# A change to a kernel

A Trainium2 kernel in raw Bass. Each change is traced through the code before it is run; then its result is given, and at the end why.

## The inputs

From the reference program:

~~~python
D_MODEL = 1024
BATCH = 1
SEQ = 256
DEPTH = 1
ATTN_HEADS = 8
ATTN_KV_HEADS = 2
ATTN_GROUP = ATTN_HEADS // ATTN_KV_HEADS
ATTN_HEAD_DIM = 64
ATTN_WIDTH = ATTN_HEADS * ATTN_HEAD_DIM
KV_WIDTH = ATTN_KV_HEADS * ATTN_HEAD_DIM
WINDOW = 128
ATTN_BLOCK = 128
HGRN_HEADS = 4
HGRN_DK = 128
HGRN_DV = 128
HGRN_WIDTH = HGRN_HEADS * HGRN_DK
HGRN_V_WIDTH = HGRN_HEADS * HGRN_DV
HGRN_CHUNK = 32
N_BRANCHES = 2
IN_WIDTH = ATTN_WIDTH + 2 * KV_WIDTH + 2 * HGRN_WIDTH + 2 * HGRN_V_WIDTH + N_BRANCHES * D_MODEL
PEER_HEADS = 8
PEER_N_KEYS = 128
PEER_N_EXPERTS = PEER_N_KEYS * PEER_N_KEYS
PEER_KEY_DIM = 128
PEER_TOPK = 16
PEER_TOKEN_BLOCK = 128
EPS = 1e-6
MASK_VALUE = -1e30
N_MEM = 256
D_MIX = D_MODEL
D_A = D_MIX // 4
D_B = D_MIX // 4
D_C = D_MIX // 2
H_A = 4
H_B = 4
H_C = 4
DH_A = D_A // H_A
DH_B = D_B // H_B
DH_C = D_C // H_C
CHUNK = 128
CONV_B = 31
CONV_C = 4
CONV_F = 3
N_XHEADS = 4
DH_X = D_MODEL // N_XHEADS
D_FF = ((8 * D_MODEL // 3 + 255) // 256) * 256
def setup_inputs(seed=0):
    out = dict(first_inputs(seed))
    for name, value in second_inputs(seed + 1).items():
        if name != "x":
            out[name + "_2"] = value
    return out
def setup_inputs(seed=0):
    import zlib
    import numpy as np
    out = dict(_drawn_inputs(seed))
    spreads = {}
    factors = {'hgrn_lb_logits': 3.351,
     'norm_mix_g_2': 2.989,
     'b_igate_2': 64.0,
     'ln_a_g_2': 8.0,
     'ln_a_b_2': 8.0,
     'conv_b_b_2': 4.061,
     'gn_b_g_2': 8.0,
     'gn_b_b_2': 8.0,
     'conv_c_b_2': 3.574,
     'hn_c_g_2': 7.824,
     'skip_c_2': 8.0,
     'norm_x_g_2': 8.0,
     'norm_mem_g_2': 8.0,
     'norm_ffn_g_2': 11.962,
     'conv_f_b_2': 17.227,
     'final_g_2': 7.844}
    for name, (base, spread) in spreads.items():
        noise = np.random.default_rng([zlib.crc32(name.encode()), seed]).standard_normal(out[name].shape)
        drawn = base * np.exp(spread * noise) if base else spread * noise
        out[name] = __import__('jax').numpy.asarray(drawn.astype(out[name].dtype))
    for name, factor in factors.items():
        out[name] = (out[name] * factor).astype(out[name].dtype)
    return out
~~~

## The kernel

This version passes the check below. Parts that the changes do not touch are left out, as marked.

~~~python
from contextlib import ExitStack
import numpy as np
import concourse.bass as bass
from concourse import mybir
ALU = mybir.AluOpType
ACT = mybir.ActivationFunctionType
F32 = mybir.dt.float32
F32R = mybir.dt.float32r
BF16 = mybir.dt.bfloat16
F16 = mybir.dt.float16
U32 = mybir.dt.uint32
I32 = mybir.dt.int32
AX = mybir.AxisListType.X
P = 128
D = 1024
T = 256
TB = 2
KD = D // P
DFF = 2816
EPS = 1e-6
LN_EPS = 1e-5
NEG = -1e30
UNIT = 1024
NRAW = 4
NSPL = 3
OB = 8
OP = OB // 2
GATE_UP = 2.0 ** 15
NG = 32
NJ = P // NG
NPK = P // NJ
TD = T - NG
NGRP = TD // OB
EARLY = 10
G_DENSE = 70
REP_AT = 51
DOT_AT = [55 + 3 * g // 2 for g in range(EARLY)] + [71 + 2 * (14 * g // 11) for g in range(NPK - EARLY)]
ACC_AT = [57 + 2 * g for g in range(NPK)]
MEM_AT = 81
GATHERS = {}
for _g, _u in enumerate(DOT_AT + [P + _n for _n in ACC_AT]):
    GATHERS.setdefault(_u - 5, []).append(_g)
STREAMS = [
# ... lines 44 to 65 left out
KEEP = [
# ... lines 67 to 72 left out
CON2 = [
    ("mean64", 128), ("mean128", 128), ("ones", 128), ("causal", 128), ("sel", 512), ("lng", 256), ("lnb", 256),
    ("wsT", 512), ("bs", 256), ("wgate", 288), ("cbw", 62), ("cbb", 2), ("gng", 2), ("gnb", 2), ("ccw", 16),
    ("ccb", 4), ("hng", 4), ("skip", 4), ("bi", 1), ("bf", 1),
]
def offsets(table):
    at, out = 0, {}
    for name, n in table:
        out[name] = (at, n)
        at += n
    return out, at
KOFF, NKEEP = offsets(KEEP)
NFIRST = KOFF["iota"][0]
OFF0, NCON0 = offsets(CON0)
OFF1, NCON1 = offsets(CON1)
OFF2, NCON2 = offsets(CON2)
BASE, NU = {}, 0
for _name, _k in STREAMS:
    BASE[_name] = NU
    NU += _k
def pair_table():
    stages = [
        ("w_in_t", 0, 18, 2, "ev_act"), ("w_in_g", 0, 16, 2, "ev_act"), ("w_ap", 0, 4, 1, "ev_dve"),
        ("w_hp", 0, 4, 1, "ev_dve"), ("w_pq", 0, 16, 2, "ev_act"), ("u", 0, 128, 2, "ev_act"),
        ("w_xk", 0, 6, 2, "ev_act"), ("w2_t", 0, 8, 2, "ev_act"), ("w2_o", 0, 4, 2, "ev_act"),
        ("w2_v", 0, 2, 2, "ev_act"), ("w2_u", 0, 2, 2, "ev_act"), ("w_xk2", 0, 2, 2, "ev_act"),
        ("w_xq", 0, 8, 2, "ev_act"), ("w_up", 0, 44, 2, "ev_dve"),
    ]
    last, freed, first, n = [], [], {}, {"ev_act": 0, "ev_dve": 0}
    for name, a, b, size, by in stages:
        first[name] = len(last)
        for u in range(a, b, size):
            n[by] += 1
            last.append(BASE[name] + u + size - 1)
            freed.append((by, n[by]))
    return last, freed, first
PAIR_LAST, PAIR_FREED, PAIR = pair_table()
def on_pool(i):
    slot = i - 2
    z = slot - BASE["u"]
    if 0 <= z < 52:
        return True
    if slot == BASE["w_xk"] or i in (BASE["w_pq"] + 1, BASE["w_up"] + 1):
        return True
    return BASE["w2_t"] + 6 <= slot < BASE["w2_t"] + 14
def low_table():
    out, n = [], {"lo_dve": 0, "lo_pool": 0}
    for i in range(NU):
        by = "lo_pool" if on_pool(i) else "lo_dve"
        n[by] += 1
        out.append((by, n[by]))
    return out
LOW = low_table()
UNITS = [(name, i) for name, k in STREAMS for i in range(k)]
ACC0 = {name: i + 1 for i, name in enumerate(("w_out", "w2_out", "w_xo", "w_down"))}
ACC1 = {name: i + 1 for i, name in enumerate(("w_out", "w2_out", "w_xo", "w_down"))}
ACC2 = {name: i + 1 for i, name in enumerate(("w_out", "w_xo", "w_down"))}
PARTS = {0: 1, 3: 2, 4: 3}
SCALED = (0, 6, 10, 18, 26, 34)
SCALED0 = {1: 2, 5: 6}
B_TAPS = (2, 0, 0, 3, 6, 7, 7, 6)
U1_STEPS = (1,) * 13 + (2,)
SEMS = """
hi lo_dve lo_pool w acc0 acc1 acc2 ev_act ev_dve
n_sq n_sum n_rstd n_scaled n_scaled0 n_tr n_hi n_lo r_add r_part final half
sig lb_dve lb_act at_bias at_pe at_act at_dve hi_ev hg_pe hg_act hg_dve mg_sum mg_hi mg_lo
sc_pe sc_act rt_pe rt_act rt_dve g_og g_pe g_mul ca_hi ca_lo
wsT wg_hi wg_lo gr_pe gr_act gr_dve ma_pe ma_act ma_dve ma_pool mb_pe mb_act mb_dve mc_pe mc_act mc_dve
hd_pe hd_act hd_dve hd_pool mask xv_ev cr_pe cr_act cr_dve
ff_a ff_c ff_g ff_h ff_lo
own_act own_dve own_pool zeros x_sq hi_half lo_half lo_first f_xg f_xd f_act hd_mask
pk_idx pk_rep pk_used pk_act v_tile v_b v_sum v_tr
""".split()
class Own:
    def __init__(self, sem):
        self.sem, self.n = sem, 0
    def __call__(self, ins):
        self.n += 1
        return ins.then_inc(self.sem, 1)
class Side:
    def __init__(self):
        self.lists, self.marks = [[], [], [], []], set()
    def step(self, n=1):
        for _ in range(n):
            for z in self.lists:
                went = False
                while z and not went:
                    try:
                        next(z[0])
                        went = True
                    except StopIteration:
                        z.pop(0)
    def drain(self):
        while any(self.lists):
            self.step()
    def until(self, mark):
        while mark not in self.marks:
            self.step()
def build(nc, x, mem, wdram, keep_d, con0_d, con1_d, con2_d, keys_d, w2c_d, gf_d, gf2_d,
          gffn_d, utab, out):
    ctx = ExitStack()
    with ctx:
        def sb(name, n, dt=F32, c=ctx):
            return c.enter_context(nc.sbuf_tensor(name, [P, n], dt))
        def sem(name):
            return ctx.enter_context(nc.semaphore(name))
        banks = [ctx.enter_context(nc.psum_tensor(f"bank{i}", [P, 512], F32)) for i in range(8)]
        raw = [sb(f"raw{i}", UNIT) for i in range(NRAW)]
        whi = [sb(f"whi{i}", UNIT, F32R) for i in range(NSPL)]
# ... lines 182 to 217 left out
        def pick(tile, at, table):
            def f(name, a=0, b=None):
                o, n = table[name]
                return tile[:, at + o + a:at + o + (n if b is None else b)]
            return f
        def t3(ap, a):
            return ap.rearrange("p (a b) -> p a b", a=a)
        def t4(ap, a, b):
            return ap.rearrange("p (a b c) -> p a b c", a=a, b=b)
        def two(ap, n):
            return [t3(a, n) for a in ap]
        def sub(ap, a, b):
            return [z[:, a:b] for z in ap]
        def a1(at, n):
            return A1[:, at:at + n]
        def a2(at, n):
            return A2[:, at:at + n]
        at0 = NCON2 + D + 1536
        def a3(at, n):
            assert at0 + at + n <= 24576, (at, n)
            return A3[:, at0 + at:at0 + at + n]
        K_ = pick(keep, 0, KOFF)
# ... lines 240 to 278 left out
        AT = h_AT.rearrange("p (b h t) -> p b h t", b=2, h=4)
        hSv = h_S.rearrange("p (h n v) -> p h n v", h=4, n=8)
        hiv = hi_s.rearrange("p (b h v) -> p b h v", b=2, h=4)
        def att_views(blk):
            nk = P * (blk + 1)
            Sv = S_s[:, 0:8 * nk].rearrange("p (h s) -> p h s", h=8)
            Ev = S_e[:, 0:8 * nk].rearrange("p (h s) -> p h s", h=8)
            Bv = t3(bias8, 8)[:, :, 256 - nk:256]
            pTv = [pT[:, kv * 1024:kv * 1024 + nk * 4].rearrange("p (a h t) -> p a h t", a=blk + 1, h=4)
                   for kv in range(2)]
            return nk, Sv, Ev, Bv, pTv
# ... lines 290 to 309 left out
        def pk_slot(g):
            return g % 3 if g < EARLY else 3 + g % 3
        def pk_buf(g):
            return a2((26112, 27136, 16896, 28672, 29696, 30720)[pk_slot(g)], 1024)
        def pk_landed(g):
            return s_pick[pk_slot(g)], 16 * ((g if g < EARLY else g - EARLY) // 3 + 1)
        def both_cuts(n):
            z, o = (first_cut, n * T) if n < 2 else (hT, n % 8 * T)
            return t3(z[:, :], 2)[:, :, o:o + TD]
        def cut(part, n):
            return both_cuts(n)[:, part, :]
        v_banks = (0, 1, 2, 3, 5, 6, 4, 4)
        out_banks = ((7, 0), (1, 2))
        def v_cols(k):
            return 256 if k == KD - 1 else 0
# ... lines 325 to 367 left out
        def row_(i):
            return rows[0:4, i * T:i * T + T]
# ... lines 370 to 382 left out
        def gate_bank(half, g):
            return 7 if half else g % 4
        def W(i):
            return whi[i % NSPL][:, :], wlo[i % NSPL][:, :]
        def pe_program(e):
# ... lines 388 to 390 left out
            def use(b):
                if free[b]:
                    e.wait_ge(*free[b])
                free[b] = None
            def mm(o, l, r, st=True, sp_=True):
                return e.matmul(o, l, r, start=st, stop=sp_, skip_group_check=True)
            def three(o, a, b, start, stop):
                mm(o, a[0], b[0], start, False)
                mm(o, a[0], b[1], False, False)
                return mm(o, a[1], b[0], False, stop)
            def tr(o, i):
                k = i.shape[0]
                return e.transpose(o, i, ident[0:k, 0:k])
            def unit(i):
                by, n = LOW[i]
                e.wait_ge(s[by], n)
                return W(i)
            def spin(n, bk):
                use(bk)
                for _ in range(n):
                    mm(banks[bk][:, :], zero_b[:, :], zero_b[:, :].unsqueeze(1).to_broadcast([P, 4, P]))
# ... lines 412 to 425 left out
            def norm_tile(j, src, b, k):
                if k % 2 == 0:
                    if b == 0 and j in SCALED0:
                        e.wait_ge(s["n_scaled0"], SCALED0[j] + k // 2 + 1)
                    else:
                        e.wait_ge(s["n_scaled"], SCALED[j] + (4 * b if j not in SCALED0 else 0) + k // 2 + 1)
                o = (k // 4 * 2 + b) * P
                ins = tr(banks[k % 4][:, o:o + P], src[:, b * D + k * P:b * D + (k + 1) * P])
                if b:
                    ins.then_inc(s["n_tr"], 1)
            def first_head(src, spins):
                def tile(b, k):
                    if k % 2 == 0:
                        if b == 0 and k < 4:
                            e.wait_ge(s["n_scaled0"], k // 2 + 1)
                        else:
                            e.wait_ge(s["n_scaled"], k // 2 - 1 if b == 0 else 3 + k // 2)
                    o = (k // 4 * 2 + b) * P
                    ins = tr(banks[k % 4][:, o:o + P], src[:, b * D + k * P:b * D + (k + 1) * P])
                    if b:
                        ins.then_inc(s["n_tr"], 1)
# ... lines 447 to 455 left out
                wa, wb = (two(W(i), KD) for i in range(2))
                e.wait_ge(s["lo_dve"], 1)
                for k in range(KD):
                    e.wait_ge(s["n_lo"], k + 1)
                    if k < 4:
                        tile(1, k + 4)
                    if k == 4:
                        e.wait_ge(s["hi"], 1)
                        e.wait_ge(s["lo_half"], 1)
                    ins = three(banks[4][:, 0:256], [z[:, k, :] for z in wa], [z[:, k, :] for z in hTv], k == 0,
# ... lines 466 to 468 left out
                for k in range(KD):
                    if k == 4:
                        e.wait_ge(s["lo_dve"], 2)
                    ins = three(banks[4][:, 256:512], [z[:, k, :] for z in wb], [z[:, k, :] for z in hTv], k == 0,
                                k == KD - 1)
# ... lines 474 to 505 left out
            def normed(j):
                return lambda k: e.wait_ge(s["n_lo"], 8 * j + 2 * (k // 2) + 2) if k % 2 == 0 else None
# ... lines 508 to 533 left out
            def lin_A(u0, src, K, N, bks, ready, pair=True, split=None):
                per, nh = UNIT // N, N // 512
                def block(u, b, wv, half=None):
                    for kk in range(per):
                        k = u * per + kk
                        for h in range(nh) if half is None else (half,):
                            if k == 0:
                                use(bks[b * nh + h])
                            ins = three(banks[bks[b * nh + h]][:, :], [z[:, k, b * P:(b + 1) * P] for z in src],
                                        [z[:, kk, h * 512:(h + 1) * 512] for z in wv], k == 0, k == K - 1)
                    return ins
# ... lines 545 to 558 left out
                block(units - 2, 0, wa)
                block(units - 1, 0, wb).then_inc(s["acc0"], 1)
                if nh == 2:
                    block(units - 2, 1, wa, 0)
                    block(units - 1, 1, wb, 0).then_inc(s["acc1"], 1)
                    if split is not None:
                        for c in range(2):
# ... lines 566 to 574 left out
                            if not c:
                                ins.then_inc(s["acc2"], 1)
                        for i, (by, n) in enumerate((("r_add", 4 * split + 4), ("r_add", 4 * split + 2),
                                                     ("r_add", 4 * split + 3), ("r_part", PARTS[split]))):
# ... lines 579 to 586 left out
            def attention(blk):
                nk, Sv, Ev, Bv, pTv = att_views(blk)
                a0, d0 = (0, 4)[blk], (0, 8)[blk]
                e.wait_ge(s["ev_act"], 3)
                for h2 in range(4):
                    use(h2)
# ... lines 593 to 624 left out
            def hgrn_rec(n):
                b, r = n // 4, 32 * (n % 4)
                e.wait_ge(s["hg_act"], 7)
                e.wait_ge(s["hi_ev"], 2)
                use(n % 3)
                for h in range(4):
                    ins = mm(banks[n % 3][:, h * P:(h + 1) * P], kdT[r:r + 32, b, h, :], hiv[r:r + 32, b, h, :])
                ins.then_inc(s["hg_pe"], 1)
                free[n % 3] = (s["hg_dve"], 13 + n)
            def hgrn_inner(z):
                e.wait_ge(s["hg_dve"], 12)
                bk = (7, 3)[z]
                use(bk)
                for q in range(2):
                    for b in range(TB):
                        mm(banks[bk][:, q * T + b * P:q * T + (b + 1) * P], hiv[:, b, 2 * z + q, :], AT[:, b, 2 * z + q, :],
                           q == 0 and b == 0, False)
            def hgrn_out(n):
                e.wait_ge(s["hg_dve"], 12 + n)
                for z in range(2):
                    for q in range(2):
                        h = 2 * z + q
                        ins = mm(banks[(7, 3)[z]][:, q * T + n * 32:q * T + n * 32 + 32], hSv[:, h, n, :],
                                 q_s[:, h * T + n * 32:h * T + n * 32 + 32], False, n == 7)
                    if n == 7:
                        ins.then_inc(s["hg_pe"], 1)
# ... lines 651 to 702 left out
            def routing(b):
                for _ in range(29):
                    yield
                e.wait_ge(s["rt_dve"], 4 * b + 2)
                use(b)
                for q, z in enumerate([sel_i[0], sel_i[1], bex]):
                    ins = tr(banks[b][:, q * P:(q + 1) * P], z)
                ins.then_inc(s["rt_pe"], 1)
                free[b] = (s["rt_dve"], 4 * b + 3)
                yield
            def gates(half):
                o1 = t4(oh1[:, :], OP, P)
                o2 = og[:, :].rearrange("p (m j i r) -> p m j i r", m=OP, j=2, r=2)
                for g in range(NGRP):
                    G = NGRP * half + g
# ... lines 718 to 742 left out
            def bridge():
                yield
                yield
                yield
                yield
                norm_pe(3, scr3, spins=(0, 4))
                yield
# ... lines 750 to 802 left out
            def head_mask(j):
                use(2 + j)
                mm(banks[2 + j][:, :], identb, maskb, True, False)
                for h in (2 * j, 2 * j + 1):
                    ins = mm(banks[2 + j][:, (h % 2) * 256:(h % 2) * 256 + 256], C2("sel", h * P, (h + 1) * P)[0:4, :],
                             pm, False, h % 2 == 1)
                free[2 + j] = (s["hd_act"], 2 * j + 2)
                return ins
            def mask_mid():
                e.wait_ge(s["mask"], 2)
                head_mask(1).then_inc(s["hd_mask"], 1)
                yield
# ... lines 815 to 885 left out
            def cross_scores(h2, b):
                e.wait_ge(s["ev_act"], PAIR_FREED[PAIR["w_xq"] + 2 * h2 + 1][1])
                use(b)
                pb = t3(banks[b][:, :], 2)
                for q in range(2):
                    for k in range(2):
                        ins = mm(pb[:, q, :], qT2[:, 2 * (2 * h2 + q) + k, b * P:(b + 1) * P],
                                 kT2[:, 2 * (2 * h2 + q) + k, :], k == 0, k == 1)
                ins.then_inc(s["cr_pe"], 1)
                free[b] = (s["cr_act"], 6 * h2 + b + 1)
            def cross_mid(h2):
                cross_scores(h2, 0)
                yield
# ... lines 899 to 964 left out
            for b in range(TB):
                for g in range(4):
                    e.wait_ge(s["ev_act"], PAIR_FREED[PAIR["w_pq"] + 2 * g + 1][1])
                    use(g)
                    for q in range(4):
# ... lines 970 to 979 left out
            def down(n, w, k):
                bk, o = banks[v_banks[k]], v_cols(k) + NG
                h, l = (z[:, k, :] for z in w)
                two_cuts, one = both_cuts(n), cut(0, n)
                if k < 6:
                    mm(bk[:, o:o + 2 * TD], h, two_cuts, n == 0, False)
                    return mm(bk[:, o:o + TD], l, one, False, False)
                mm(bk[:, o:o + TD], h, one, n == 0 and k == 6, False)
                mm(bk[:, o:o + TD], h, cut(1, n), False, False)
                return mm(bk[:, o:o + TD], l, one, False, False)
            def turn(k):
                e.wait_ge(*((s["v_sum"], k + 1) if k < 6 else (s["v_b"], 7)))
                for b in range(TB):
                    bk = out_banks[k // 4][b]
                    if k % 4 == 0:
                        use(bk)
                    ins = tr(banks[bk][:, k % 4 * P:(k % 4 + 1) * P], vT[:, k, b * P:(b + 1) * P])
                ins.then_inc(s["v_tr"], 1)
# ... lines 998 to 1059 left out
            side.step()
            side.lists[2].append(mixer_a())
            lin_T(BASE["w2_u"], 2, hTv, KD)
            for i in range(2):
                bks = ((4, 5), (6, 7))[i]
                lin_A(BASE["w_xv"] + 4 * i, mT, KD, 512, bks, lambda k: None, False)
                for b in range(TB):
                    free[bks[b]] = (s["xv_ev"], 2 * i + b + 1)
            def mixed(k):
                j = k // 2
                side.until(("y_a", "y_b", "y_c0", "y_c1")[j])
                e.wait_ge(s[("ma_dve", "mb_dve", "hd_dve", "hd_dve")[j]], (8, 6, 15, 16)[j])
            lin_A(BASE["w2_out"], yT, KD, D, (4, 5, 6, 7), mixed)
            for i in range(4):
                free[4 + i] = (s["r_add"], 8 + i + 1)
            side.drain()
            def norm_x():
                norm_pe(4, xs2)
                yield
            side.lists[0].append(norm_x())
            lin_T(BASE["w_xk2"], 2, mT, KD)
            side.drain()
            side.lists[0].append(cross())
            lin_T(BASE["w_xq"], 8, hTv, KD, normed(4))
            def head_ready(k):
                h = k // 2
                side.until(f"o{h}")
                e.wait_ge(s["cr_dve"], 6 * (h // 2) + 5 + h % 2)
            lin_A(BASE["w_xo"], oT2, KD, D, (4, 5, 6, 7), head_ready, split=3)
            norm_head(5, xs, BASE["w_up"], (4, 1, 2))
            lin_T(BASE["w_up"] + 2, 42, hTv, KD)
            lin_A(BASE["w_down"], aF, 22, D, (0, 1, 2, 3), lambda k: e.wait_ge(s["ff_lo"], k + 1), split=4)
        def act_program(e):
            side = Side()
            pair = [0]
            own = Own(s["own_act"])
            def act(o, i, func, **kw):
                return e.activation(o, i, func, **kw)
            def hi(i):
                if i >= NU:
                    return
                e.wait_ge(s_raw[i % NRAW], 16 * (i // NRAW + 1))
                if i >= NSPL:
                    e.wait_ge(s["w"], i - NSPL + 1)
                act(W(i)[0], raw[i % NRAW][:, :], ACT.Copy).then_inc(s["hi"], 1)
            def squares(src, scratch, b, h):
                o = b * D + h * 512
                act(scratch[:, o:o + 512], src[:, o:o + 512], ACT.Square, scale=float(D ** -0.5),
                    accum_out=small[:, 4 * b + h:4 * b + h + 1]).then_inc(s["n_sq"], 1)
            def residual_squares(r, scratch, blocks=range(TB)):
                for b in blocks:
                    for h in range(2):
                        e.wait_ge(s["r_add"], 4 * r + 2 * b + h + 1)
                        squares(xres, scratch, b, h)
            def part_squares(r, scratch):
                for b, h, n in ((0, 0, 512), (0, 1, 512), (1, 0, 512), (1, 1, 256)):
                    if n == 512:
                        e.wait_ge(s["r_add"], 4 * r + 2 * b + h + 1)
                    else:
                        e.wait_ge(s["r_part"], PARTS[r])
                    o = b * D + h * 512
                    act(scratch[:, o:o + n], xres[:, o:o + n], ACT.Square, scale=float(D ** -0.5),
                        accum_out=small[:, 4 * b + h:4 * b + h + 1]).then_inc(s["n_sq"], 1)
            def scaled0(r, dst, n=4):
                e.wait_ge(s["n_rstd"], 2 * r + 1)
                for c in range(n):
                    act(dst[:, c * 256:c * 256 + 256], xres[:, c * 256:c * 256 + 256], ACT.Copy, scale=small[:, 2:3]
                        ).then_inc(s["n_scaled0"], 1)
            def norm_hi_tiles(j, gname, tiles=range(KD)):
                for k in tiles:
                    e.wait_ge(s["n_tr"], 8 * j + k + 1)
                    o = k // 4 * 256
                    act(hTv[0][:, k, :], banks[k % 4][:, o:o + 256], ACT.Copy, scale=K_(gname, k, k + 1)
                        ).then_inc(s["n_hi"], 1)
            def norm_hi(j, gname, dst, k2, bks=(0, 1, 2, 3)):
                e.wait_ge(s["n_tr"], 8 * j + (4 + k2 + 1 if j != 2 else 2 * k2 + 2))
                for kk in range(2):
                    k = 2 * k2 + kk
                    act(dst[0][:, k, :], banks[bks[k2]][:, kk * 256:(kk + 1) * 256], ACT.Copy,
                        scale=K_(gname, k, k + 1)).then_inc(s["n_hi"], 1)
            def lin_T(u0, units, evict, after=None, per=1, steps=(1,)):
                for u in range(units):
                    i = u0 + u
                    hi(i + 2)
                    if (u + 1) * per % 2 == 0:
                        q = pair[0]
                        e.wait_ge(s["w"], i + 1)
                        evict((u + 1) * per - 2, t3(banks[4 + q % 3][:, :], 2))
                        pair[0] += 1
                    if after:
                        after(u)
                    side.step(steps[(i + 1) % len(steps)])
            def lin_A(u0, units, per=1, ready=None, hold=False, pair=True):
                for u in range(units):
                    if ready:
                        ready(u * per)
                    if not (hold and u == units - 1):
                        hi(u0 + u + 2)
                    if not pair or u != units - 2:
                        side.step()
# ... lines 1160 to 1190 left out
            def hgrn():
# ... lines 1192 to 1199 left out
                act(eb, h_b, ACT.Exp).then_inc(s["hg_act"], 1)
                act(h_kinv, h_b, ACT.Exp, scale=-1.0).then_inc(s["hg_act"], 1)
                yield
                act(decay.unsqueeze(2), bl, ACT.Exp).then_inc(s["hg_act"], 1)
# ... lines 1204 to 1222 left out
                e.wait_ge(own.sem, own.n)
                act(h_b, h_b, ACT.Exp, scale=-0.5).then_inc(s["hg_act"], 1)
                yield
                yield
# ... lines 1227 to 1229 left out
            def late_gates():
# ... lines 1231 to 1236 left out
                for n in range(8):
# ... lines 1238 to 1240 left out
                    z = (ga if n < 4 else gh)[:, 2 * (n % 4):2 * (n % 4) + 2, :]
                    e.wait_ge(s["ev_act"], PAIR_FREED[PAIR["w_in_g"] + n][1])
                    act(z, z, ACT.Sigmoid).then_inc(s["sig"], 1)
                    yield
            def routing(b):
                for _ in range(21):
                    yield
                e.wait_ge(s["rt_dve"], 4 * b + 1)
                act(bex, bex, ACT.Exp).then_inc(s["rt_act"], 1)
                yield
                for _ in range(8):
                    yield
            def cut_acts(n):
                if n > 127:
                    return
                e.wait_ge(s["g_mul"], NGRP if n < 64 else 2 * NGRP)
                if n >= 2:
                    e.wait_ge(s["w"], BASE["v"] + max(n - 7, 0))
                act(cut(0, n), acts[:, n, :], ACT.Copy).then_inc(s["ca_hi"], 1)
# ... lines 1260 to 1287 left out
            def gate_rows():
# ... lines 1289 to 1297 left out
                e.wait_ge(s["gr_dve"], 3)
                act(emm, mm_, ACT.Exp, scale=-1.0).then_inc(s["gr_act"], 1)
                e.wait_ge(s["gr_dve"], 4)
                act(t0[:, P:T], t0[:, P:T], ACT.Exp).then_inc(s["gr_act"], 1)
                yield
            def mixer_a():
                for _ in range(4):
                    yield
                e.wait_ge(s["ma_dve"], 7)
                act(yT[0][:, 0:2, :], t3(vg, 2), ACT.Copy).then_inc(s["ma_act"], 1)
                side.marks.add("y_a")
                yield
            def mixer_b():
# ... lines 1311 to 1321 left out
                e.wait_ge(own.sem, own.n)
                act(conv_p, conv_p, ACT.Exp, scale=-0.5).then_inc(s["mb_act"], 1)
                yield
                yield
# ... lines 1326 to 1334 left out
            def mixer_c():
# ... lines 1336 to 1345 left out
                for q, dst in enumerate([qTm, kTm]):
                    for j in range(2):
                        e.wait_ge(s["mc_pe"], 2 * q + j + 1)
                        act(dst[:, 2 * j:2 * j + 2, :], t3(banks[2 * q + j][:, :], 2), ACT.Copy,
                            scale=float(np.float32(P ** -0.5)) if q == 0 else 1.0).then_inc(s["mc_act"], 1)
                    yield
                for b in range(TB):
# ... lines 1353 to 1356 left out
                for h in range(4):
                    act(xcv[:, h, :], xcv[:, h, :], ACT.Copy, scale=C2("skip", h, h + 1)).then_inc(s["mc_act"], 1)
                yield
                e.wait_ge(s["gr_dve"], 5)
# ... lines 1361 to 1368 left out
                for h in range(4):
                    e.wait_ge(s["hd_act"], h + 1)
                    act(ksc[:, h, :], knm[:, h, :], ACT.Copy, scale=Em[:, h, 0, P - 1:P]).then_inc(s["hd_act"], 1)
                yield
                for j in range(2):
# ... lines 1374 to 1376 left out
                for h in range(4):
                    e.wait_ge(s["hd_pe"], 6 + h)
                    act(comb[:, h, :], banks[h][:, 258:387], ACT.Copy, scale=wic[:, h:h + 1]).then_inc(s["hd_act"], 1)
                yield
                yield
# ... lines 1382 to 1418 left out
            def copy_to(dst, n0=0):
                return lambda n, pb: act(dst[:, n0 + n:n0 + n + 2, :], pb, ACT.Copy).then_inc(s["ev_act"], 1)
            for b, landed in enumerate([s_in, s_in2]):
                e.wait_ge(landed, 16)
                squares(xres, scr, b, 0)
            scaled0(0, scr, 2)
            e.wait_ge(s_w0, 16)
            act(W(0)[0][:, 0:512], raw[0][:, 0:512], ACT.Copy).then_inc(s["hi_half"], 1)
            e.wait_ge(s_raw[0], 16)
            act(W(0)[0][:, 512:UNIT], raw[0][:, 512:UNIT], ACT.Copy).then_inc(s["hi"], 1)
            e.wait_ge(s_keep, 16)
            norm_hi_tiles(0, "g_mix", range(3))
            e.wait_ge(s_raw[1], 16)
            act(W(1)[0][:, 0:512], raw[1][:, 0:512], ACT.Copy).then_inc(s["hi_half"], 1)
            norm_hi_tiles(0, "g_mix", range(3, 6))
            act(W(1)[0][:, 512:UNIT], raw[1][:, 512:UNIT], ACT.Copy).then_inc(s["hi"], 1)
            norm_hi_tiles(0, "g_mix", range(6, KD))
            e.wait_ge(s["lb_dve"], 1)
# ... lines 1437 to 1441 left out
            act(aqT[:, 4, :], banks[6][:, 0:256], ACT.Copy)
            act(av, banks[6][:, 256:512], ACT.Copy).then_inc(s["ev_act"], 1)
            pair[0] += 1
            def take_in(n, pb):
                dst, func = [(q_s, ACT.Silu), (f_s, ACT.Sigmoid), (hg_s, ACT.Copy)][n // 4]
                act(t3(dst, 4)[:, n % 4:n % 4 + 2, :], pb, func).then_inc(s["ev_act"], 1)
            side.lists[0] += [attention(0), attention(1)]
            lin_T(BASE["w_in_t"] + 6, 8, take_in)
# ... lines 1450 to 1455 left out
            def take_gate(n, pb):
                act(ga[:, n:n + 2, :] if n < 8 else gh[:, n - 8:n - 6, :], pb, ACT.Copy).then_inc(s["ev_act"], 1)
            e.wait_ge(s["at_dve"], 13)
            side.lists[2].append(late_gates())
            lin_T(BASE["w_in_g"], 16, take_gate)
            def after_dve(n, pb):
                pass
            def merge_hi(n, pb=None):
                if n:
                    e.wait_ge(s["mg_sum"], n // 2)
                    act(mrg[0][:, n - 2:n, :], ga[:, n - 2:n, :], ACT.Copy).then_inc(s["mg_hi"], 1)
# ... lines 1467 to 1480 left out
            def gelu(n0):
                def f(n, pb):
                    if TD * (n0 + n + 2) > 15872:
                        e.wait_ge(s["rt_dve"], 8)
                    if TD * (n0 + n + 2) > 16896:
                        e.wait_ge(s["pk_used"], EARLY)
                    act(acts[:, n0 + n:n0 + n + 2, :], pb[:, :, 0:TD], ACT.Gelu).then_inc(s["ev_act"], 1)
                return f
            def rep_h(u):
                if REP_AT < u < REP_AT + NJ:
                    q = slice(NG * (u - REP_AT), NG * (u - REP_AT + 1))
                    e.wait_ge(s["pk_rep"], 1)
                    act(hrep[q, :], hrep[0:NG, :], ACT.Copy).then_inc(s["pk_rep"], 1)
# ... lines 1494 to 1496 left out
            def first_cuts(u):
                if u == 64:
                    cut_acts(0)
                    cut_acts(1)
# ... lines 1501 to 1533 left out
            def take2(n0):
                def f(n, pb):
                    n += n0
                    dst, func = ((aT, ACT.Copy) if n < 2 else (gT, ACT.Sigmoid) if n < 4 else
                                 (xcT[:, n - 4:n - 2, :], ACT.Copy) if n < 8 else
                                 (ocT[:, n - 8:n - 6, :], ACT.Sigmoid) if n < 12 else (uT, ACT.Gelu))
                    act(dst, pb, func).then_inc(s["ev_act"], 1)
                return f
            side.lists[2].append(gate_rows())
# ... lines 1543 to 1550 left out
            e.wait_ge(s["w"], BASE["w2_v"] + 2)
            act(vg, banks[4 + pair[0] % 3][:, :], ACT.Gelu).then_inc(s["ev_act"], 1)
            pair[0] += 1
            side.step()
# ... lines 1555 to 1566 left out
            def norm_x():
                for k2 in range(4):
                    norm_hi(4, "g_x2", hTv, k2)
                yield
# ... lines 1571 to 1580 left out
            def ffn_copy(n, pb):
                j = n // 2
                z = (j % 4) * T
                if j >= 4:
                    e.wait_ge(s["ff_lo"], j - 3)
                act(gF[:, z:z + T], pb[:, 0, :], ACT.Copy).then_inc(s["ff_a"], 1)
            def ffn_rest(u):
                if u % 2 == 0 and 2 <= u < 46:
                    j = u // 2 - 1
                    z = (j % 4) * T
                    e.wait_ge(s["ff_c"], j + 1)
                    act(gF[:, z:z + T], cF[:, z:z + T], ACT.Gelu, bias=K_("cfb", j, j + 1)).then_inc(s["ff_g"], 1)
                elif u % 2 and 3 <= u < 47:
                    j = (u - 3) // 2
                    z = (j % 4) * T
                    e.wait_ge(s["ev_dve"], 8 + j + 1)
                    act(aF[0][:, j, :], cF[:, z:z + T], ACT.Copy).then_inc(s["ff_h"], 1)
            e.wait_ge(s_rest, 16)
# ... lines 1599 to 1603 left out
            for i in range(3):
# ... lines 1605 to 1611 left out
                z = xg[:, i * 512:(i + 1) * 512]
                act(z, z, ACT.Copy, scale=small[:, 4 * (i // 2) + 2:4 * (i // 2) + 3]).then_inc(s["f_act"], 1)
            e.wait_ge(s["f_act"], 3)
            e.dma_start(out[P:2 * P, 0:512], xg[:, D:D + 512]).then_inc(s_out, 16)
        def dve_program(e):
# ... lines 1617 to 1619 left out
            def again():
                e.wait_ge(own.sem, own.n)
            def ts(o, i, s1, s2, op0, op1=ALU.bypass):
                if s2 is None:
                    return e.tensor_scalar(o, i, s1, None, op0)
                return e.tensor_scalar(o, i, s1, s2, op0, op1)
            def tt(o, a, b, op):
                return e.tensor_tensor(o, a, b, op)
            def stt(o, a, z, b, op0, op1, **kw):
                return e.scalar_tensor_tensor(o, a, z, b, op0, op1, **kw)
            def lo(i):
                if i < NU and LOW[i][0] == "lo_dve":
                    e.wait_ge(s["hi"], i + 1)
                    h, l = W(i)
                    tt(l, raw[i % NRAW][:, :], h.bitcast(F32), ALU.subtract).then_inc(s["lo_dve"], 1)
            def rms_sum(r, b):
                st = small[:, 4 * b:4 * b + 4]
                e.wait_ge(s["n_sq"], 4 * r + 2 * b if r else b + 1)
                ts(st[:, 3:4], st[:, 0:1], st[:, 1:2], EPS, ALU.add, ALU.add).then_inc(s["n_sum"], 1)
            def scaled(r, src, dst, b, part=range(4)):
                e.wait_ge(s["n_rstd"], 2 * r + b + 1)
                for c in part:
                    o = b * D + c * 256
                    ts(dst[:, o:o + 256], src[:, o:o + 256], small[:, 4 * b + 2:4 * b + 3], None, ALU.mult
                       ).then_inc(s["n_scaled"], 1)
            def norm_scale(r, src, dst, b):
                rms_sum(r, b)
                scaled(r, src, dst, b)
            def norm_lo(j, gname, dst, k2, bks=(0, 1, 2, 3)):
                e.wait_ge(s["n_hi"], 8 * j + 2 * k2 + 2)
                for kk in range(2):
                    k = 2 * k2 + kk
                    stt(dst[1][:, k, :], banks[bks[k2]][:, kk * 256:(kk + 1) * 256], K_(gname, k, k + 1),
                        dst[0][:, k, :].bitcast(F32), ALU.mult, ALU.subtract).then_inc(s["n_lo"], 1)
            def add(stage, b0, last, b, h):
                e.wait_ge(*((s["acc0"], ACC0[stage]), (s["acc1"], ACC1[stage]), (s["w"], last))[b * (h + 1)])
                o = b * D + h * 512
                tt(xres[:, o:o + 512], banks[b0 + 2 * b + h][:, :], xres[:, o:o + 512], ALU.add).then_inc(s["r_add"], 1)
            def add_and_sum(stage, b0, last, r):
                add(stage, b0, last, 0, 0)
                add(stage, b0, last, 0, 1)
                add(stage, b0, last, 1, 0)
                rms_sum(r, 0)
                add(stage, b0, last, 1, 1)
# ... lines 1664 to 1690 left out
            def part_norm(stage, b0, last, r, dst):
                part_add_and_sum(stage, b0, last, r, dst)
                scaled(r, xres, dst, 1)
            def norm_lo_tiles(j, gname, tiles=range(KD)):
                for k in tiles:
                    e.wait_ge(s["n_hi"], 8 * j + k + 1)
                    o = k // 4 * 256
                    stt(hTv[1][:, k, :], banks[k % 4][:, o:o + 256], K_(gname, k, k + 1), hTv[0][:, k, :].bitcast(F32),
                        ALU.mult, ALU.subtract).then_inc(s["n_lo"], 1)
            def residual_norm(stage, b0, last, r, dst):
                add_and_sum(stage, b0, last, r)
                scaled(r, xres, dst, 0)
                rms_sum(r, 1)
                scaled(r, xres, dst, 1)
            def final_scale(r, g, b):
                e.wait_ge(s["n_rstd"], 2 * r + b + 1)
                for h in range(2):
                    z = xres[:, b * D + h * 512:b * D + (h + 1) * 512]
                    stt(z, z, small[:, 4 * b + 2:4 * b + 3], g[:, h * 512:(h + 1) * 512], ALU.mult, ALU.mult
                        ).then_inc(s["final"], 1)
# ... lines 1711 to 1723 left out
            def lin_A(u0, units, per=1, ready=None, hold=False, pair=True):
                for u in range(units):
                    if ready:
                        ready(u * per)
                    if not (hold and u == units - 1):
                        lo(u0 + u + 2)
                    if not pair or u != units - 2:
                        side.step()
            def conv(dst, src, w, taps):
                own(ts(dst, src, w(taps - 1), None, ALU.mult))
                for j in range(taps - 1):
                    z = taps - 1 - j
                    again()
                    ins = stt(dst[:, z:T], src[:, 0:T - z], w(j), dst[:, z:T], ALU.mult, ALU.add)
                    if j < taps - 2:
                        own(ins)
                return ins
# ... lines 1741 to 1990 left out
            def gates(half):
# ... lines 1992 to 2012 left out
                def weigh(g):
                    G, t = NGRP * half + g, g * OB
                    e.wait_ge(s["ev_act"], PAIR_FREED[PAIR["u"] + 31 + 32 * half][1])
                    e.wait_ge(s["g_pe"], G + 1)
                    sl = acts[:, lo64:lo64 + 64, t:t + OB]
                    stt(sl, banks[gate_bank(half, g)][:, :].rearrange("p (t i) -> p i t", t=OB), 1.0 / GATE_UP, sl,
                        ALU.mult, ALU.mult).then_inc(s["g_mul"], 1)
# ... lines 2020 to 2026 left out
            def cut_acts(n):
                if n > 127:
                    return
                e.wait_ge(s["ca_hi"], n + 1)
                tt(cut(1, n), acts[:, n, :], cut(0, n).bitcast(F32), ALU.subtract).then_inc(s["ca_lo"], 1)
# ... lines 2032 to 2048 left out
                def total(k):
                    e.wait_ge(s["v_b"], k + 1)
                    tt(vT[:, k, :], banks[v_banks[k]][:, 0:T], vb[:, k, :], ALU.add).then_inc(s["v_sum"], 1)
                def add_turned(h, b):
                    e.wait_ge(s["v_tr"], 4 * h + 4)
                    z = xres[:, b * D + h * 512:b * D + (h + 1) * 512]
                    tt(z, banks[out_banks[h][b]][:, :], z, ALU.add).then_inc(s["r_add"], 1)
# ... lines 2056 to 2121 left out
            def mixer_a():
                e.wait_ge(s["ev_act"], PAIR_FREED[PAIR["w2_v"]][1])
                zs = [(vg[:, b * 256:(b + 1) * 256], stg[:, 16 * b:16 * b + 16]) for b in range(TB)]
                for z, o in zs:
# ... lines 2126 to 2143 left out
                ya = t3(vg, 2)
                e.wait_ge(s["ev_act"], PAIR_FREED[PAIR["w2_u"]][1])
                e.wait_ge(s["ma_pe"], 1)
                for b in range(TB):
# ... lines 2148 to 2157 left out
            def mixer_b():
                e.wait_ge(s["ev_act"], PAIR_FREED[PAIR["w2_t"] + 1][1])
                own(tt(aT, aT, gT, ALU.mult))
                acc = t3(banks[7][:, :], 2)
# ... lines 2162 to 2202 left out
            def mixer_c():
                yield
                for j2 in range(2):
                    yield
                    if j2 == 0:
                        e.wait_ge(s["ev_act"], PAIR_FREED[PAIR["w2_t"] + 2][1])
                    else:
                        e.wait_ge(s["ev_act"], PAIR_FREED[PAIR["w2_t"] + 3][1])
                    tap = [0, 0]
                    for i in range(3, -1, -1):
# ... lines 2213 to 2270 left out
                yield
                e.wait_ge(s["ev_act"], PAIR_FREED[PAIR["w2_o"] + 1][1])
                e.wait_ge(s["mc_act"], 15)
                for j in range(2):
# ... lines 2275 to 2325 left out
            h, l = W(0)
            tt(l[:, 0:512], raw[0][:, 0:512], h[:, 0:512].bitcast(F32), ALU.subtract).then_inc(s["lo_dve"], 1)
            e.wait_ge(s_keep, 16)
            norm_lo_tiles(0, "g_mix")
            e.wait_ge(s["hi"], 2)
            h, l = W(1)
            tt(l[:, 512:UNIT], raw[1][:, 512:UNIT], h[:, 512:UNIT].bitcast(F32), ALU.subtract).then_inc(s["lo_dve"], 1)
            l0, l1 = C1("lb", 0, 4), C1("lb", 4, 8)
            e.wait_ge(s_con1, 16)
# ... lines 2335 to 2357 left out
            def merge_a(n, pb):
                e.wait_ge(s["sig"], 3 + n // 2)
                tt(ga[:, n:n + 2, :], ga[:, n:n + 2, :], pb, ALU.mult).then_inc(s["ev_dve"], 1)
            def merge_h(n, pb):
                e.wait_ge(s["sig"], 7 + n // 2)
                tt(gh[:, n:n + 2, :], gh[:, n:n + 2, :], pb, ALU.mult).then_inc(s["ev_dve"], 1)
                e.wait_ge(s["ev_dve"], 4 + n // 2 + 1)
                tt(ga[:, n:n + 2, :], ga[:, n:n + 2, :], gh[:, n:n + 2, :], ALU.add).then_inc(s["mg_sum"], 1)
                merge_lo(n)
            def merge_lo(n):
                if n:
                    e.wait_ge(s["mg_hi"], n // 2)
                    tt(mrg[1][:, n - 2:n, :], ga[:, n - 2:n, :], mrg[0][:, n - 2:n, :].bitcast(F32), ALU.subtract
                       ).then_inc(s["mg_lo"], 1)
# ... lines 2372 to 2434 left out
            def norm_x():
                for k2 in range(4):
                    norm_lo(4, "g_x2", hTv, k2)
                yield
            side.lists[0].append(norm_x())
            lin_T(BASE["w_xk2"], 2)
            side.drain()
            side.lists[0].append(cross())
            lin_T(BASE["w_xq"], 8)
            lin_A(BASE["w_xo"], 8, 1, lambda k: side.until(f"o{k // 2}"), hold=True)
            part_norm("w_xo", 4, BASE["w_xo"] + 8, 6, xs)
            norm_lo_tiles(5, "g_ffn2")
            def ffn_conv(n, pb):
                j = n // 2
                z = (j % 4) * T
                e.wait_ge(s["ff_a"], j + 1)
                if j >= 4:
                    e.wait_ge(s["ff_lo"], j - 3)
                conv(cF[:, z:z + T], gF[:, z:z + T], lambda i: K_("cfw", 3 * j + i, 3 * j + i + 1), 3
                     ).then_inc(s["ff_c"], 1)
            def ffn_rest(u):
                if u % 2 == 0 and 4 <= u < 48:
                    j = u // 2 - 2
                    z = (j % 4) * T
                    e.wait_ge(s["ff_h"], j + 1)
                    tt(aF[1][:, j, :], cF[:, z:z + T], aF[0][:, j, :].bitcast(F32), ALU.subtract
                       ).then_inc(s["ff_lo"], 1)
                elif u % 2 and 3 <= u < 47:
                    j = (u - 3) // 2
                    z = (j % 4) * T
                    e.wait_ge(s["ff_g"], j + 1)
                    q = PAIR["w_up"] + j
                    tt(cF[:, z:z + T], gF[:, z:z + T], t3(banks[4 + q % 3][:, :], 2)[:, 1, :], ALU.mult
                       ).then_inc(s["ev_dve"], 1)
            lin_T(BASE["w_up"], 44, ffn_conv, ffn_rest)
            for u in range(22):
                lo(BASE["w_down"] + u + 2)
                ffn_rest(44 + u)
            part_add_and_sum("w_down", 0, NU, 7, xs)
            e.wait_ge(s["n_rstd"], 16)
            z = xres[:, D + 512:2 * D]
            stt(z, z, small[:, 6:7], gfin2[:, 512:D], ALU.mult, ALU.mult).then_inc(s["final"], 1)
        def pool_program(e):
            side = Side()
            own = Own(s["own_pool"])
            def lo(i):
                if i < NU and LOW[i][0] == "lo_pool":
                    e.wait_ge(s["hi"], i + 1)
                    h, l = W(i)
                    e.tensor_tensor(l, raw[i % NRAW][:, :], h.bitcast(F32), ALU.subtract).then_inc(s["lo_pool"], 1)
            def rstd(r, blocks=range(TB)):
                for b in blocks:
                    st = small[:, 4 * b:4 * b + 4]
                    e.wait_ge(s["n_sum"], 2 * r + b + 1)
                    e.tensor_tensor(st[:, 2:3], st[:, 3:4], mhalf, ALU.pow).then_inc(s["n_rstd"], 1)
            def gather(g):
                if g == 0:
                    e.wait_ge(s["pk_idx"], 1)
                if g == EARLY:
                    e.wait_ge(s["rt_dve"], 8)
                if g >= 3 and not EARLY <= g < EARLY + 3:
                    e.wait_ge(s["pk_used"], g - 2)
                table, i = (utab, g) if g < NPK else (vtab, g - NPK)
                e.indirect_dma_start(out=pk_buf(g), out_offset=None, in_=table,
                                     in_offset=bass.IndirectOffsetOnAxis(ap=pk_idx[:, i:i + 1], axis=0)
                                     ).then_inc(s_pick[pk_slot(g)], 16)
            def units(u0, n, steps=(1,)):
                for i in range(u0, u0 + n):
                    lo(i + 2)
                    u = i - BASE["u"]
                    for g in GATHERS.get(u, ()):
                        gather(g)
                    side.step(steps[(i + 1) % len(steps)])
            def mixer_c():
                e.wait_ge(s["hd_dve"], 7)
                e.tensor_tensor(hq, hq, mhalf.to_broadcast([P, 8]), ALU.pow).then_inc(s["hd_pool"], 1)
                yield
            def mixer_a():
                for b in range(TB):
                    o = stg[:, 16 * b:16 * b + 16]
                    e.wait_ge(s["ma_dve"], b + 1)
                    e.tensor_tensor(o[:, 9:10], o[:, 8:9], mhalf, ALU.pow).then_inc(s["ma_pool"], 1)
                yield
            def mem_norm():
                for _ in range(4):
                    yield
                rstd(2)
                yield
            e.memset(zero_b[:, :], 0.0).then_inc(s["zeros"], 1)
            own(e.memset(mhalf, -0.5))
            vtab = wdram["v"].rearrange("n p d -> (n p) d")
            e.wait_ge(own.sem, own.n)
            rstd(0)
            e.wait_ge(s["hi"], 1)
            h, l = W(0)
            e.tensor_tensor(l[:, 512:UNIT], raw[0][:, 512:UNIT], h[:, 512:UNIT].bitcast(F32), ALU.subtract
# ... lines 2531 to 2581 left out
        def sp_program(e):
            def fetch(i):
                if i >= NRAW:
                    by, n = LOW[i - NRAW]
                    e.wait_ge(s[by], n)
                if i == NRAW:
                    e.wait_ge(s["lo_half"], 1)
                if i == NRAW + 1:
                    e.wait_ge(s["lo_half"], 2)
                name, k = UNITS[i]
                e.dma_start(raw[i % NRAW][:, :], wdram[name][k]).then_inc(s_raw[i % NRAW], 16)
            def fetch_to(i):
                while at[0] < min(i, NU):
                    fetch(at[0])
                    at[0] += 1
# ... lines 2597 to 2600 left out
            name, k = UNITS[0]
            e.dma_start(raw[0][:, 0:512], wdram[name][k][:, 0:512]).then_inc(s_w0, 16)
            e.dma_start(raw[0][:, 512:UNIT], wdram[name][k][:, 512:UNIT]).then_inc(s_raw[0], 16)
            at[0] = 1
            fetch_to(2)
# ... lines 2606 to 2635 left out
        def _(e):
            sp_program(e)
        @block.tensor
        def _(e):
            pe_program(e)
        @block.vector
        def _(e):
            dve_program(e)
        @block.scalar
        def _(e):
            act_program(e)
        @block.gpsimd
        def _(e):
            pool_program(e)
def fill(table, n, values):
    c = np.zeros((P, n), np.float32)
    for name, a in values.items():
        o, w = table[name]
        c[0:a.shape[0], o:o + w] = a
    return c
# ... lines 2656 to 2671 left out
def tiles_T(w):
    K, N = w.shape[0] // P, w.shape[1] // P
    per = UNIT // (K * P)
    a = w.reshape(K, P, N, P).transpose(2, 1, 0, 3)
    return np.ascontiguousarray(a.reshape(N // per, per, P, K * P).transpose(0, 2, 1, 3).reshape(N // per, P, -1))
def tiles_A(w):
    K, N = w.shape[0] // P, w.shape[1]
    per = UNIT // N
    return np.ascontiguousarray(w.reshape(K // per, per, P, N).transpose(0, 2, 1, 3).reshape(K // per, P, per * N))
def cols(v, n):
    return np.asarray(v).reshape(n, P).T
def rep(v):
    return np.broadcast_to(v, (P, v.shape[-1]))
def gate_columns(w):
    o = np.zeros((P, KD, 36), np.float32)
    for q in range(2):
        o[:, :, 32 * q:32 * q + 4] = w[:, 4 * q:4 * q + 4].reshape(KD, P, 4).transpose(1, 0, 2)
    return o.reshape(P, KD * 36)
# ... lines 2690 to 2746 left out
def kernel(**inputs):
# ... lines 2748 to 2757 left out
    aps = {k: nc.dram_tensor(f"in_{k}", list(z.shape), _mybir.dt.float32, kind="ExternalInput").ap()
           for k, z in arrays.items()}
    out = nc.dram_tensor("out", [T, D], _mybir.dt.float32, kind="ExternalOutput").ap()
# ... lines 2761 to 2765 left out
~~~

## The check

Each version is built for the chip and then run in the instruction-level simulator with its race detector on. The run must end, and the outputs must be finite and agree with the reference within bounds. A version can fail by a data race, a semaphore race, a deadlock, NaN or inf, wrong values, a read of memory that it has not written, or a refusal by the build. The simulator fills memory that was never written with NaN and refuses most reads of bytes that still belong to an earlier tile.

## Change 1, to the kernel above

~~~diff
--- before.py
+++ after.py
@@ -115,11 +115,13 @@
     if slot == BASE["w_xk"] or i in (BASE["w_pq"] + 1, BASE["w_up"] + 1):
         return True
     return BASE["w2_t"] + 6 <= slot < BASE["w2_t"] + 14
+def by_dma(i):
+    return BASE["v"] + 20 <= i < BASE["v"] + 24
 def low_table():
-    out, n = [], {"lo_dve": 0, "lo_pool": 0}
+    out, n = [], {"lo_dve": 0, "lo_pool": 0, "lo_dma": 0}
     for i in range(NU):
-        by = "lo_pool" if on_pool(i) else "lo_dve"
-        n[by] += 1
+        by = "lo_dma" if by_dma(i) else "lo_pool" if on_pool(i) else "lo_dve"
+        n[by] += 16 if by == "lo_dma" else 1
         out.append((by, n[by]))
     return out
 LOW = low_table()
@@ -133,7 +135,7 @@
 B_TAPS = (2, 0, 0, 3, 6, 7, 7, 6)
 U1_STEPS = (1,) * 13 + (2,)
 SEMS = """
-hi lo_dve lo_pool w acc0 acc1 acc2 ev_act ev_dve
+hi lo_dve lo_pool lo_dma neg w acc0 acc1 acc2 ev_act ev_dve
 n_sq n_sum n_rstd n_scaled n_scaled0 n_tr n_hi n_lo r_add r_part final half
 sig lb_dve lb_act at_bias at_pe at_act at_dve hi_ev hg_pe hg_act hg_dve mg_sum mg_hi mg_lo
 sc_pe sc_act rt_pe rt_act rt_dve g_og g_pe g_mul ca_hi ca_lo
@@ -1102,6 +1104,8 @@
                 if i >= NSPL:
                     e.wait_ge(s["w"], i - NSPL + 1)
                 act(W(i)[0], raw[i % NRAW][:, :], ACT.Copy).then_inc(s["hi"], 1)
+                if by_dma(i):
+                    act(W(i)[1], raw[i % NRAW][:, :], ACT.Copy, scale=-1.0).then_inc(s["neg"], 1)
             def squares(src, scratch, b, h):
                 o = b * D + h * 512
                 act(scratch[:, o:o + 512], src[:, o:o + 512], ACT.Square, scale=float(D ** -0.5),
@@ -2482,6 +2486,9 @@
                     e.wait_ge(s["hi"], i + 1)
                     h, l = W(i)
                     e.tensor_tensor(l, raw[i % NRAW][:, :], h.bitcast(F32), ALU.subtract).then_inc(s["lo_pool"], 1)
+                elif i < NU and by_dma(i):
+                    e.wait_ge(s["neg"], LOW[i][1] // 16)
+                    e.dma_start(W(i)[1], raw[i % NRAW][:, :], accum_op=ALU.add).then_inc(s["lo_dma"], 16)
             def rstd(r, blocks=range(TB)):
                 for b in blocks:
                     st = small[:, 4 * b:4 * b + 4]
~~~

### Trace

1. Hunks in order.
   - `by_dma(i)` is true for i = V+20 to V+23, with V = `BASE["v"]`. `low_table` gets a third counter, `lo_dma`, that grows by 16 per unit, so the four entries are ("lo_dma", 16), 32, 48, 64.
   - `SEMS` gains `lo_dma` and `neg`.
   - ACT's `hi(i)` gains a second `act` from `raw[i % NRAW]` into `W(i)[1]` with scale -1.0, incrementing `neg`.
   - Pool's `lo(i)` gains a branch that waits on `neg` and starts an accumulating DMA from `raw[i % NRAW]` onto `W(i)[1]`, incrementing `lo_dma` by 16.

2. Arithmetic. The old low part was `raw - hi`. Does -raw + raw give zero instead? `whi` is declared F32R, so `act(W(i)[0], ...)` writes a rounded copy. The declaration of `wlo` is left out, but it is used without a bitcast beside `whi` in `three`. If it is F32R, the second act writes -round(raw), and adding raw gives raw - hi, as before. If it were plain fp32 the sum would be 0. The deciding line is unseen; no finding is built on it.

3. Legality. An accumulating DMA must be issued from GpSimd, and the Trainium skill's DMA page says the same of a cast, with a float32r destination always casting. `e` in `pool_program` is that queue. Both sides are SBUF, [128, 1024], contiguous, 4 KiB per partition. The skill does not say whether accumulate and cast may be combined in one DMA. That stays a small residue for a build refusal.

4. Other consumers of `LOW`.
   - DVE's `lo` tests `LOW[i][0] == "lo_dve"`, so it skips the four units.
   - Pool's first branch tests "lo_pool", so the `elif` is reached.
   - PE's `unit` and SP's `fetch` wait on `s[by], n` from the table, so they wait on `lo_dma` at 16, 32, 48, 64.
   - Later `lo_dve` numbers drop by 4, both in the table and in what DVE increments. The literal waits `lo_dve` 1 and 2 belong to units 0 and 1, far before V.

   Counts agree.

5. First unit, i = V+20. Does the new ACT write hit a `wlo` slot that PE still reads? `hi` has `e.wait_ge(s["w"], i - NSPL + 1)`, which is w >= V+18: PE is through unit V+17, the last user of slot i % 3. PE had waited for that unit's low part before using it, so its writer is finished too. `raw` has landed through the `s_raw` wait at the top of `hi`. Both acts stand behind those waits.

6. Neg to DMA. Pool waits `neg` >= `LOW[i][1] // 16` = 1, 2, 3, 4. Only ACT increments `neg`, once per unit in ascending order. The increment is attached to the act itself, so it fires on completion and the base value is in place before the accumulate reads it. PE also needs `W(i)[0]`, now without a direct wait on `hi`. The `hi` act precedes the `neg` act on the same engine, whose queue the skill calls strict FIFO, and `neg` leads to `lo_dma`. That chain holds, provided the `lo_dma` wait really stands for this unit's DMA.

7. Does Pool reach these calls, and can it block there? `units` calls `lo(i + 2)`, then `gather`. The keys of `GATHERS`, counted from `BASE["u"]`, run for the second table from P + 57 - 5 = 180. The last first-table dot is 71 + 2·(14·21 // 11) = 123, so key 118. If v follows u's 128 units directly (`STREAMS` is left out), no gather falls near u = 146 to 149, where these four `lo` calls are made. ACT's `hi(i)` depends on `w` up to unit i-3 and on `raw`, not on Pool's later work. PE at V+20 needs Pool's DMA, which needs ACT's `neg`, which needs w >= V+18. No cycle shows in the printed lines.

8. How many of these DMAs can be in flight on `lo_dma`? Take the waits before each issue:
   - V+20: ACT needs w >= V+18.
   - V+21: ACT needs w >= V+19, meaning PE through V+18.
   - V+22: ACT needs w >= V+20, meaning PE through V+19.
   - V+23: ACT needs w >= V+21, meaning PE through V+20, which itself waited `lo_dma` >= 16.

   `raw` for V+21 and V+22 sits in other slots; their fetches wait on the low parts of V+17 and V+18, not on V+20. Pool has no wait on `lo_dma` between issues: its loop waits only on `neg`. So the DMAs of V+20, V+21 and V+22 may all be in flight at once.

9. Does Pool's single queue save this? On SWDGE all 16 engines post +1 each and finish independently. The skill's DMA page states that with two in-flight DMAs on one semaphore, the wait for the first can pass before it has fully landed, because early completions of the second fill the count. It also states that the same queue does not order completions. Nothing printed makes an engine lagging on V+20's share finish before another engine posts for V+21.

10. Run it. PE's `unit(V+20)` waits `lo_dma` >= 16. Possible state: 15 engines have posted for V+20 and one of them has also posted for V+21, giving 16, while the sixteenth engine's share of `W(V+20)[1]` still holds -round(raw). PE then reads those partitions mid-accumulate. SP's `fetch(V+24)` waits on the same count and may overwrite `raw[(V+20) % 4]` while the DMA is reading it.

11. Is the same true of the kernel's other DMA streams? `fetch` uses `s_raw[i % NRAW]`, one semaphore per slot, and its reissue waits on the low part, which follows the landing. Gathers use `s_pick[pk_slot(g)]`, with `pk_used` before slot reuse. Those keep one DMA per semaphore in flight; `lo_dma` is a single semaphore for a stream. The middle waits have the same defect: 32 for V+21 can be reached with help from V+22, and 48 for V+22 with help from V+23. Only the last, 64, needs every increment.

12. Weighing. Arithmetic, slot reuse, counts and `neg` ordering close or rest on an unseen dtype. The finding is that the wait for 16 on `lo_dma` can be met by increments of different DMAs which nothing orders. It comes from the dependency structure and not from a particular timing. The resulting early reads would be a data race downstream, but the first condition met is the ambiguous wait on the semaphore. Residual alternatives are a refusal of the accumulating, casting DMA and a detector that takes one queue's increments as ordered. The forecast is a semaphore race.

Verdict before the run: it fails with a semaphore race (chance of passing: 21 in 100).

### Result

The version failed with a semaphore race.

~~~text
SemaphoreRace: SP (I-505) waits for semaphore $103 s_lo_dma >= 16, which can be met by Pool (I-18877) (incremented it to 16) and also by Pool (I-18879) (incremented it to 32): on hardware the wait may pass after either.
~~~

## Trying a fix

Steps 8 to 10 of the trace found this. SP's I-505, likely `fetch` for V+24, waits for `s_lo_dma` >= 16. I-18877 and I-18879 are Pool's DMAs for V+20 and V+21, both possibly in flight. Each DMA needs its own semaphore, for PE's waits and the middle counts too.

~~~diff
--- before.py
+++ after.py
@@ -119,8 +119,8 @@
     return BASE["v"] + 20 <= i < BASE["v"] + 24
 def low_table():
-    out, n = [], {"lo_dve": 0, "lo_pool": 0, "lo_dma": 0}
+    out, n = [], {"lo_dve": 0, "lo_pool": 0}
     for i in range(NU):
-        by = "lo_dma" if by_dma(i) else "lo_pool" if on_pool(i) else "lo_dve"
-        n[by] += 16 if by == "lo_dma" else 1
+        by = f"lo_dma{i - BASE['v'] - 20}" if by_dma(i) else "lo_pool" if on_pool(i) else "lo_dve"
+        n[by] = n.get(by, 0) + (16 if by_dma(i) else 1)
         out.append((by, n[by]))
     return out
@@ -136,5 +136,5 @@
 U1_STEPS = (1,) * 13 + (2,)
 SEMS = """
-hi lo_dve lo_pool lo_dma neg w acc0 acc1 acc2 ev_act ev_dve
+hi lo_dve lo_pool lo_dma0 lo_dma1 lo_dma2 lo_dma3 neg w acc0 acc1 acc2 ev_act ev_dve
 n_sq n_sum n_rstd n_scaled n_scaled0 n_tr n_hi n_lo r_add r_part final half
 sig lb_dve lb_act at_bias at_pe at_act at_dve hi_ev hg_pe hg_act hg_dve mg_sum mg_hi mg_lo
@@ -2488,6 +2488,6 @@
                     e.tensor_tensor(l, raw[i % NRAW][:, :], h.bitcast(F32), ALU.subtract).then_inc(s["lo_pool"], 1)
                 elif i < NU and by_dma(i):
-                    e.wait_ge(s["neg"], LOW[i][1] // 16)
-                    e.dma_start(W(i)[1], raw[i % NRAW][:, :], accum_op=ALU.add).then_inc(s["lo_dma"], 16)
+                    e.wait_ge(s["neg"], i - BASE["v"] - 19)
+                    e.dma_start(W(i)[1], raw[i % NRAW][:, :], accum_op=ALU.add).then_inc(s[LOW[i][0]], 16)
             def rstd(r, blocks=range(TB)):
                 for b in blocks:
~~~

Each of the four semaphores receives exactly one DMA's 16 increments, so the table's wait for 16 in PE and SP means that this unit's DMA has landed. `neg` is still awaited at 1 to 4. Three more semaphores are needed, likely within the 256 on the core, of which some are reserved. What remains is the accumulate onto the low part, whose dtype is unseen and whose values were not yet compared, and any left-out line that names the old counter. A pass is the likelier outcome. Chance of passing: 80 in 100.

The patched version passed the check.

The run confirms that four semaphores close the race and that the build and the values hold in the simulator; the patched version was not run on a chip. The patch cures the fault and gives up no overlap and no part of the change. "Each DMA needs its own semaphore" asks too much: V+23's DMA could share V+20's, since its `neg` follows PE's use of V+20. That SP's wait is `fetch` for V+24 was a guess.

## Why change 1 failed

The deciding rule is that a wait for a count proves one DMA's landing only if no unordered increment beyond those that the wait counts can help to reach it. The message shows the two candidates, and the Trainium skill's DMA page gives the reason: the 16 engines post +1 independently. Before the change each of these low parts was one DVE instruction, whose single increment came at its completion, in the engine's strict order. By that page a chip could meet the same fault.

The trace in hindsight. The forecast was right. Steps 8 and 9 decided it, and step 10 named SP's `fetch(V+24)`, the likely waiter.

Step 6 is false in one phrase: "now without a direct wait on `hi`". The printed `unit` waited only on its `LOW` entry before the change too. What changed is the wait of the low part's maker: by step 4 DVE's `lo`, which waited on `hi`, made these four before, and Pool's new branch waits on `neg`. The step's conclusion stands.

Step 2's dtype of `wlo` and step 7's place of v rested on left-out lines; step 3 left open accumulate with a cast. The patched version keeps the arithmetic and the DMA, so the simulator's check accepted values and build.

To carry over. When a compute step is replaced by DMAs counted on one semaphore, work out from the waits before each issue how many can be in flight. If more than one can, a cumulative threshold short of the sum of all those that may have been issued by then does not prove that the earlier DMA has landed. An increment that is ordered after the wait, or after the increments that the wait counts, does no harm.
